# A change to a kernel

A Trainium2 kernel in raw Bass. Each change is traced through the code before it is run; then its result is given, and at the end why.

## The inputs

From the reference program:

~~~python
D_MODEL = 1024
BATCH = 1
SEQ = 512
DEPTH = 2
RET_HEADS = 4
RET_DK = 128
RET_DV = 128
RET_CHUNK = 128
ROPE_BASE = 10000.0
GDN_HEADS = 4
GDN_DK = 128
GDN_DV = 128
GDN_CHUNK = 64
SHORT_CONV = 4
RET_WIDTH = RET_HEADS * RET_DV
GDN_WIDTH = GDN_HEADS * GDN_DV
MIX0_OUT = RET_WIDTH + GDN_WIDTH
MIX0_SPLITS = (RET_HEADS * RET_DK, RET_HEADS * RET_DK, RET_WIDTH, RET_WIDTH,
               GDN_HEADS * GDN_DK, GDN_HEADS * GDN_DK, GDN_WIDTH, GDN_WIDTH,
               GDN_HEADS, GDN_HEADS)
MIX0_IN = sum(MIX0_SPLITS)
D_RNN = D_MODEL
LRU_BLOCKS = 8
LRU_BLOCK = D_RNN // LRU_BLOCKS
LRU_CONV = 4
LRU_C = 8.0
D_FF = ((8 * D_MODEL // 3 + 127) // 128) * 128
FFN_CONV = 3
EPS = 1e-6
N_EVEN = (DEPTH + 1) // 2
N_ODD = DEPTH // 2
HEAD_DIM = 64
SB_HEADS = 8
SWA_HEADS = 8
SWA_KV_HEADS = 2
WINDOW = 128
BLOCK = 128
D_FF_2 = 4 * D_MODEL
ROPE_THETA = 10000.0
NORM_EPS = 1e-6
N_BRANCHES = 2
SB_WIDTH = SB_HEADS * HEAD_DIM
SWA_Q_WIDTH = SWA_HEADS * HEAD_DIM
def setup_inputs(seed=0):
    out = dict(first_inputs(seed))
    for name, value in second_inputs(seed + 1).items():
        if name != "x":
            out[name + "_2"] = value
    return out
def setup_inputs(seed=0):
    import zlib
    import numpy as np
    out = dict(_drawn_inputs(seed))
    spreads = {}
    factors = {'gdn_out_gain': 4.845,
     'lru_b_a': 8.0,
     'lru_b_x': 8.0,
     'ffn_conv_b': 4.536,
     'mix_norm_g_2': 4.674,
     'q_norm_g_2': 8.0,
     'k_norm_g_2': 8.0,
     'sinks_2': 8.0}
    for name, (base, spread) in spreads.items():
        noise = np.random.default_rng([zlib.crc32(name.encode()), seed]).standard_normal(out[name].shape)
        drawn = base * np.exp(spread * noise) if base else spread * noise
        out[name] = __import__('jax').numpy.asarray(drawn.astype(out[name].dtype))
    for name, factor in factors.items():
        out[name] = (out[name] * factor).astype(out[name].dtype)
    return out
~~~

## The kernel

This version passes the check below. Parts that the changes do not touch are left out, as marked.

~~~python
import numpy as np
import concourse.bass as bass
import concourse.mybir as mybir
F32 = mybir.dt.float32
F32R = mybir.dt.float32r
BF16 = mybir.dt.bfloat16
ALU = mybir.AluOpType
ACT = mybir.ActivationFunctionType
AX = mybir.AxisListType
P = 128
T = 512
D = 1024
KT = D // P
TC = T // P
# ... lines 15 to 30 left out
PARTS = KT // 2
# ... lines 32 to 37 left out
    cols, at = {}, 0
# ... lines 39 to 56 left out
PAIRS = 4
def beside_pairs(layer):
    merges = [("merge", layer, m, gate) for m in range(KEPT_GATES) for gate in range(2)]
    units = [("pair", layer, 0, 3)] + [("pair", layer, 1, n) for n in (3, 0, 1, 2)]
    units += [("pair", layer, 2, n) for n in (0, 3, 1, 2)] + merges[:1]
    return units + [("pair", layer, 3, n) for n in (0, 3, 1, 2)] + merges[1:]
def unit_order():
    units = [("ba",)] + [("mix", hd, n) for hd in range(HEADS) for n in range(8)]
# ... lines 65 to 75 left out
    for layer in range(LAYERS2):
# ... lines 77 to 109 left out
    def mark(self, *event):
        self.n += 1
        self.plan[event] = self.n
        return self.sem, 1
    def at(self, *event):
        return self.sem, self.plan.get(event, 1)
    def now(self):
        return self.sem, self.n
# ... lines 118 to 120 left out
    def mark(self):
        return self.sem, 1
    def at(self, u):
        return self.sem, u + 1
class Arena:
    def __init__(self, nc, name, base):
        self.nc, self.name, self.at = nc, name, base
    def take(self, name, shape, dt=F32):
        size = int(np.prod(shape[1:])) * (2 if dt == BF16 else 4)
        t = self.nc.alloc_sbuf_tensor_at(f"{name}_{self.name}", shape, dt, offset=self.at)
        self.at += -(-size // 32) * 32
        return t
class Kernel:
    def __init__(self, nc, plans, wstream, w_vec, w_con, xT, out):
        self.nc = nc
        self.wstream, self.w_vec, self.w_con, self.xT, self.out = wstream, w_vec, w_con, xT, out
        self.pe_done = Done(nc.alloc_semaphore("pe_done"), plans.setdefault("pe", {}))
        self.act_done = Done(nc.alloc_semaphore("act_done"), plans.setdefault("act", {}))
# ... lines 139 to 162 left out
        self.y_hi = sbuf("y_hi", [P, KT, T], F32R)
# ... lines 164 to 171 left out
        self.rstd = sbuf("rstd", [P, T])
# ... lines 173 to 175 left out
        self.bank = [nc.alloc_psum_tensor(f"bank{b}", [P, T], F32) for b in range(8)]
        self.ident, self.ones, self.halves = (self.con[:, CON[n][0]:CON[n][0] + P] for n in ("ident", "ones", "halves"))
    def vcol(self, name, i=0, n=1):
        at = VEC[name] + i
        return self.vec[:, at:at + n]
    def const(self, name):
        at, w = CON[name]
        return self.w_con[:, at:at + w]
def mixer_memory(k):
    take = Arena(k.nc, "mix", k.base).take
# ... lines 186 to 196 left out
    k.mg, k.mrot, k.k_sq = [take(n, [P, T]) for n in ("g", "rot", "k_sq")]
# ... lines 198 to 208 left out
    take = Arena(k.nc, "lru", k.base).take
# ... lines 210 to 214 left out
def attention_memory(k):
    arena = Arena(k.nc, "att", k.base)
    take = arena.take
    k.kept, k.zeros = take("kept", [P, 2, T + 8]), take("zeros", [P, 8])
    k.id_b, k.mask_b = take("id_b", [P, P], BF16), take("mask_b", [P, 5 * P], BF16)
    k.cos64, k.sin64 = take("cos", [P, T]), take("sin", [P, T])
    k.both_gains = take("both_gains", [P, KT])
    k.gates = take("gates", [P, KEPT_GATES, 2, T])
    shared = arena.at
    k.ffn_mem[1] = ffn_memory(k, arena)
    k.ssum2, k.masks = take("ssum2", [P, T]), take("masks", [P, 4 * P])
# ... lines 226 to 232 stand in the diff
    k.wk = k.wq
    k.rot = Arena(k.nc, "att", k.ssum_at).take("rot", [P, T])
# ... lines 235 to 244 stand in the diff
    k.ffn_mem = {0: ffn_memory(k, Arena(k.nc, "ffn", k.base))}
    mixer_memory(k)
    lru_memory(k)
    attention_memory(k)
class Fill:
    def __init__(self, units, piece):
        self.units, self.piece, self.at = list(units), piece, 0
    def part(self, n=1):
        for _ in range(n):
            if self.at < PARTS * len(self.units):
                n_unit, at = divmod(self.at, PARTS)
                self.piece(n_unit, self.units[n_unit], at)
                self.at += 1
    def rest(self):
        self.part(PARTS * len(self.units) - self.at)
# ... lines 260 to 262 left out
def interleave(*tasks):
    order = sorted((first + (last - first) * (i + 1) / n, j)
                   for j, (_, n, first, last) in enumerate(tasks) for i in range(n))
    for _, j in order:
        next(tasks[j][0], None)
    for steps, *_ in tasks:
        assert next(steps, None) is None
ROWS = PAIRS * TC
STEP = 6
STICK_SLOTS = STEP * (ROWS + 1) + 1
PAIR_SLOTS = STEP * TC
PART_AT = (10, 22)
WINDOW_SLOTS = PAIR_SLOTS * (PAIRS - 1) + PART_AT[1] + 11
def filling(fill, parts):
    for _ in range(parts - 1):
# ... lines 278 to 286 stand in the diff
def ret_scores(k, j):
    b, at = ((2, 0), (3, 0), (5, 0), (5, 2 * P))[j]
# ... lines 289 to 294 stand in the diff
    return k.bank[2 + half][:, 0:seen_keys(i)]
def wq_sums(k):
# ... lines 297 to 305 stand in the diff
    return slice(half * 64, half * 64 + 64)
def by_tile(x):
    return x[:].rearrange("p (c i) -> p c i", c=TC)
def pe_program(k):
    pe, bank = k.nc.tensor, k.bank
    act_done, dve_done, unit_done, lo_done = k.act_done, k.dve_done, k.unit_done, k.lo_done
    mark = k.pe_done.mark
    emptied = {}
    def product(dst, slot, b, rh, rl, start, stop):
        wh = k.w_hi[:, slot, b * P:b * P + P]
        wl = k.w_lo[:, slot, b * P:b * P + P]
        pe.matmul(dst, wh, rh, start=start, stop=False)
        pe.matmul(dst, wh, rl, start=False, stop=False)
        return pe.matmul(dst, wl, rh, start=False, stop=stop)
    def blocks(u, b, ks, xh, xl, K, made=None):
        if ks[0] == 0:
            pe.wait_ge(*lo_done.at(u))
            if b in emptied:
                by, event = emptied[b]
                pe.wait_ge(*by.at(*event))
# ... lines 326 to 345 left out
    def wave_by_tile(names, xh, xl, event, made, lags, between=None):
        begun, rest = names[:len(lags)], names[len(lags):]
        for kk in range(KT):
            pe.wait_ge(*dve_done.at(*made(kk)))
            for name, lag in zip(begun, lags):
                if kk >= lag:
                    blocks(UNIT[name], BANK[name], [kk - lag], xh, xl, KT)
        if between:
            between()
        for name, lag in zip(begun, lags):
            if lag:
                blocks(UNIT[name], BANK[name], range(KT - lag, KT), xh, xl, KT)
# ... lines 358 to 360 left out
    def sum_squares(dst, src, stage):
        pe.wait_ge(*(k.pool_done if stage == ("ffn", 0) else dve_done).at("ssum", stage, KT - 1))
        pe.matmul(dst, k.ones, src[:], start=True, stop=True).then_inc(*mark("norm", stage))
# ... lines 364 to 378 left out
    def fill_piece(n, name, at):
        u = UNIT[name]
        blocks(u, BANK[name], range(2 * at, 2 * at + 2), k.x_hi, k.x_lo, KT)
        if at == PARTS - 1:
            emptied[BANK[name]] = (dve_done, ("fill", u))
    first = Fill([("mix", 0, n) for n in range(2, 8)], fill_piece)
    first.part(4)
    pe.wait_ge(*dve_done.at("ba"))
    for c in range(TC):
        mm = pe.transpose(ch(bank[3], c), ch(k.mrot, c), k.ident)
# ... lines 389 to 404 left out
    def mixer_head(hd, fill):
# ... lines 406 to 443 left out
        for lev in range(1, LEVELS):
# ... lines 445 to 449 left out
            for j in {5: (0, 1), 6: (2, 3)}.get(lev, ()):
                pe.wait_ge(*{0: dve_done.at("rope", hd), 1: dve_done.at("vb", hd), 2: dve_done.at("attn", hd),
# ... lines 452 to 470 left out
            if lev == 2:
# ... lines 472 to 474 left out
                mm.then_inc(*mark("v_t", hd))
# ... lines 476 to 482 left out
        for c in range(TC):
# ... lines 484 to 486 left out
            pe.matmul(bank[6][:, 0:P], ch(mk, c), k.state[:], start=True, stop=True).then_inc(*mark("ws", hd, c))
# ... lines 488 to 501 left out
            pe.matmul(bank[4][:, 0:P], ch(k.kt, c), k.vnew[:], start=True, stop=True).then_inc(*mark("kv", hd, c))
            pe.matmul(ch(bank[7], c), k.vnew[:], ch(k.dec, c), start=False, stop=True).then_inc(*mark("o", hd, c))
# ... lines 504 to 507 left out
    def mix_out_piece(n, name, at):
# ... lines 509 to 513 left out
        if third == 0:
            by, event = emptied[b]
            pe.wait_ge(*by.at(*event))
# ... lines 517 to 527 left out
    for hd in range(HEADS):
        if hd + 1 < HEADS:
            mixer_head(hd, Fill([("mix", hd + 1, n) for n in range(8)], fill_piece))
        else:
            mixer_head(hd, Fill([("mix_out", n) for n in range(6)], mix_out_piece))
    for b, by, event in ((2, act_done, ("o_root", HEADS - 1)), (3, act_done, ("ret_root", HEADS - 1)),
                         (4, dve_done, ("state", HEADS - 1, TC)), (5, act_done, ("wt", HEADS - 1)),
                         (6, dve_done, ("vnew", HEADS - 1, TC - 1)), (7, dve_done, ("o", HEADS - 1))):
        emptied[b] = (by, event)
    for i, kk in enumerate(LATE_Y):
        for m in range(KT):
# ... lines 539 to 543 left out
            if i == 0:
                by, event = emptied[b]
                pe.wait_ge(*by.at(*event))
            mm = product(bank[b][:], u % SPLIT, 2 * (m % 4) + i, k.y_hi[:, kk, :], k.y_lo[:, kk, :], i == 0, i == 1)
# ... lines 548 to 550 left out
    def conv_ffn(layer):
        stage = ("ffn", layer)
        for first, n in FF_GROUPS:
# ... lines 554 to 562 left out
            wave([("down", layer, first, m) for m in range(KT)], k.y_hi, k.y_lo, "added",
# ... lines 564 to 567 left out
    def lru_ax(half, four):
# ... lines 569 to 571 left out
        for n in range(4 * four, 4 * four + 4):
# ... lines 573 to 576 left out
            mm = product(bank[4 + n % 4][:], u % SPLIT, n, k.y_hi[:, m, :], k.y_lo[:, m, :], True, True)
# ... lines 578 to 597 left out
    wave_by_tile([("lru_out", m) for m in range(KT)], k.y_hi, k.y_lo, "added", lambda kk: ("lru_y", kk), (0, 0))
    conv_ffn(1)
    def final_sums():
        pe.wait_ge(*dve_done.at("ssum2", "final", KT - 1))
        pe.matmul(bank[7][:], k.ones, k.ssum[:], start=True, stop=True)
        pe.matmul(bank[6][:], k.ones, k.ssum2[:], start=True, stop=True).then_inc(*mark("norm", "final"))
    def stick(layer):
# ... lines 605 to 611 stand in the diff
        def logits(g):
            i = row_tile(g)
# ... lines 614 to 620 stand in the diff
            for half in range(2):
                pe.matmul(ch(z_view(k, half, i), i), k.id_b[:], k.mask_b[:, 0:P], start=False,
# ... lines 623 to 634 stand in the diff
            if g % TC == 0 and g > 0:
                pe.wait_ge(*dve_done.at("att_y", layer, g // TC - 1))
            pe.wait_ge(*act_done.at("stick_wT", layer, g, 1))
# ... lines 638 to 658 stand in the diff
            yield
            yield
    def window(layer):
        def sums(m):
            pe.wait_ge(*act_done.at("wq_sq", layer, m))
            if m > 0:
                pe.wait_ge(*act_done.at("pT", layer, m - 1, 0))
            for n in range(TC):
                mm = pe.matmul(wq_sums(k)[:, n, :], ch(k.sq, n), k.halves[:, 0:P:64], start=True, stop=True)
            mm.then_inc(*mark("wq_sum", layer, m))
        def scores(m, part):
# ... lines 670 to 673 left out
            if part == 1 and m + 1 < PAIRS:
# ... lines 675 to 681 left out
            for n in (2 * part, 2 * part + 1):
                before = max(n - 1, 0) * P
                to = (n % 2 + 1) * 2 * P
                for half in range(2):
                    r = head_rows(half)
                    mm = pe.matmul(bank[6 + half][:, to - (n + 1) * P + before:to], k.wq[r, n * P:n * P + P], k.wk_t[r, before:(n + 1) * P],
                                   start=False, stop=n % 2 == 1, skip_group_check=True)
            mm.then_inc(*mark("scores", layer, m, part))
        def turned(m, part):
            pe.wait_ge(*dve_done.at("probs", layer, m, part))
            for half in range(2):
                for j in range(4):
                    mm = pe.transpose(ch(bank[6 + half], j), ch(k.p_t[:, half], j), k.ident)
            mm.then_inc(*mark("pT", layer, m, part))
        def output(m, part):
# ... lines 697 to 699 left out
            for at, (key, first, last, to) in enumerate(blocks):
                for half in range(2):
                    r = slice(half * 64, half * 64 + 64)
                    mm = pe.matmul(bank[6][r, to:to + (last - first) * P], k.wvt[:, key, r],
# ... lines 704 to 706 left out
        for slot in window_slots():
            for m, at in slot:
                if at == norm_slot(m, SUMS_AT):
                    sums(m)
                for part in range(2):
                    if at == PART_AT[part]:
                        scores(m, part)
                    if at == PART_AT[part] + 6:
                        turned(m, part)
                    if at == PART_AT[part] + 9:
                        output(m, part)
            yield
    def attention(layer):
# ... lines 720 to 722 left out
        first = Fill([("pair", layer, 0, n) for n in range(3)], fill_piece)
# ... lines 724 to 726 left out
            pe.wait_ge(*act_done.at("scale", ("att", 1)))
        for c in range(TC):
            mm = pe.transpose(ch(bank[7], c), ch(k.wo, c), k.ident)
        mm.then_inc(*mark("wv_t", layer))
# ... lines 731 to 737 stand in the diff
            for gate in range(2 if m >= KEPT_GATES else 0):
                project(("merge", layer, m, gate), k.x_hi, k.x_lo, "gate")
            u = UNIT["merge", layer, m, 2]
# ... lines 741 to 747 stand in the diff
                             b % 4 == 0, b % 4 == 3)
            mm.then_inc(*unit_done.mark())
    for layer in range(LAYERS2):
# ... lines 751 to 755 left out
        for g in range(MLP_GROUPS):
# ... lines 757 to 763 left out
            wave([("mlp_down", layer, g, m) for m in range(KT)], k.y_hi, k.y_lo, "added",
                 lambda kk: ("mlp_y", layer, g, kk))
def act_program(k):
    act, bank, vcol = k.nc.scalar, k.bank, k.vcol
    pe_done, act_done, dve_done, unit_done = k.pe_done, k.act_done, k.dve_done, k.unit_done
    hi_done, mark, now = k.hi_done, act_done.mark, act_done.now
    def w_split():
# ... lines 771 to 776 left out
        act.activation(k.w_hi[:, u % SPLIT, :], k.raw[:, u % RAW, :], ACT.Copy).then_inc(*hi_done.mark())
# ... lines 778 to 782 left out
    def inverse_root(dst, src, scale, *event):
        act.activation(dst, src, ACT.Ln, scale=scale, bias=k.eps_col[:]).then_inc(*mark())
        act.wait_ge(*now())
        act.activation(dst, dst, ACT.Exp, scale=-0.5).then_inc(*mark(*event))
# ... lines 787 to 792 left out
    def next_x(stage, m, gain, both_gains=False):
        act.activation(k.x_hi[:, m, :], k.h[:, m, :], ACT.Copy, scale=gain).then_inc(*mark("x_hi", stage, m))
# ... lines 795 to 797 left out
        if both_gains:
            if m >= 2:
                act.wait_ge(*dve_done.at("ssum2", stage, m - 1))
            act.activation(k.rstd[:] if m > 0 else k.ssum2[:], k.h[:, m, :], ACT.Square,
                           scale=vcol("norm_final", m)).then_inc(*mark("h_sq2", stage, m))
    def down(units, stage=None, gain=None, gain_at=0, both_gains=False):
        for m, name in enumerate(units):
            act.wait_ge(*unit_done.at(UNIT[name]))
            w_split()
            if stage:
                act.wait_ge(*dve_done.at("added", UNIT[name]))
                next_x(stage, m, k.both_gains[:, m:m + 1] if both_gains else vcol(gain, gain_at + m), both_gains)
# ... lines 810 to 814 left out
    for m in range(KT):
# ... lines 816 to 818 left out
        next_x("mix", m, vcol("norm_mix", m))
# ... lines 820 to 825 left out
    def fill_piece(n, name, at):
        if at == PARTS - 1:
            w_split()
    def taps(hd, j):
        dst, w0 = (k.mq, k.mk, k.mv)[j][hd % 2], hd * 4 + j * 16
# ... lines 831 to 835 left out
        act.activation(dst[:], k.mpad[j][:, 3:], ACT.Copy, scale=vcol("gdn_conv", w0 + 3)).then_inc(*mark())
        for s in range(3):
            act.activation(k.taps[s], k.mpad[j][:, s:s + T], ACT.Copy,
                           scale=vcol("gdn_conv", w0 + s)).then_inc(*mark("taps", hd, j))
# ... lines 840 to 855 left out
    act.activation(k.neg_a[:], vcol("a_log", 0, HEADS), ACT.Exp).then_inc(*mark("neg_a"))
# ... lines 857 to 871 left out
    def norm_root(hd, which):
        dst, b = (k.k_sq[:], 7) if which == "k" else (k.q_sq, 5 if hd > 0 else 3)
        act.wait_ge(*pe_done.at(which + "_sum", hd))
        inverse_root(dst, bank[b][:], 1.0, which + "_root", hd)
    for which in "kqv":
# ... lines 877 to 879 left out
    for which in "kq":
        norm_root(0, which)
    first.rest()
    def mixer_head(hd, fill):
# ... lines 884 to 886 left out
        at = CON["ret_decay"][0] + hd * T
# ... lines 888 to 896 left out
        act.activation(k.vt_r[:], by_tile(bank[2]), ACT.Copy).then_inc(*mark("vr_t", hd))
        fill.part(share[1])
        fill.part(share[2])
        for lev in range(1, LEVELS):
            act.wait_ge(*pe_done.at("xs", hd, lev))
            act.activation(k.xs[:], bank[4][:], ACT.Copy).then_inc(*mark("xs", hd, lev))
# ... lines 903 to 913 left out
        act.activation(k.mv[hd % 2][:], bank[4][:], ACT.Copy).then_inc(*mark("us", hd))
        act.activation(k.mk[hd % 2][:], bank[5][:], ACT.Copy).then_inc(*mark("wt", hd))
        for c in range(TC):
            fill.part()
            if c == 0:
# ... lines 919 to 922 left out
                act.activation(k.mrot[:], bank[2][:], ACT.Copy).then_inc(*mark("ret", hd))
# ... lines 924 to 932 left out
        act.activation(k.y_hi[:, hd, :], k.mrot[:], ACT.Copy).then_inc(*mark("mix_y", hd))
        act.wait_ge(*dve_done.at("o", hd))
        act.activation(k.y_hi[:, hd + HEADS, :], k.mv[hd % 2][:], ACT.Copy).then_inc(*mark("mix_y", hd + HEADS))
# ... lines 936 to 945 left out
    def conv_ffn(layer, next_stage, next_gain, next_at):
        norm(("ffn", layer))
        pad, cv = k.ffn_mem[layer]
        for first, n in FF_GROUPS:
            for i in range(first, first + n):
                for j in range(2):
# ... lines 952 to 957 left out
                    act.activation(cv[j][:], pad[j][:, 2:], ACT.Identity, scale=vcol("ffn_conv", m * 3 + layer * 132 + 2),
                                   bias=vcol("ffn_conv_b", m + layer * 44)).then_inc(*mark("tap", layer, i, j))
# ... lines 960 to 963 left out
                act.activation(k.y_hi[:, i - first, :], cv[1][:], ACT.Copy).then_inc(*mark("ffn_y", layer, i))
# ... lines 965 to 968 left out
    act.activation(k.c8[:, 0, :], vcol("lru_lambda", 0, LRU_TILES), ACT.Abs).then_inc(*mark())
# ... lines 970 to 976 left out
    def lru_tap(m):
        act.wait_ge(*dve_done.at("pad", UNIT["lru_x", m]))
        act.activation(k.xr[:, m, :], k.lpad[m % 2][:, 3:], ACT.Identity, scale=vcol("lru_conv", m * 4 + 3),
                       bias=vcol("lru_conv_b", m)).then_inc(*mark("lru_tap", m))
    def lru_x_hi(m):
        act.wait_ge(*dve_done.at("lru_conv", m))
        act.activation(k.y_hi[:, m, :], k.xr[:, m, :], ACT.Copy).then_inc(*mark("lru_xr", m))
# ... lines 984 to 1024 left out
    def lru_y(m):
        act.wait_ge(*dve_done.at("lru_out", m))
        act.activation(k.y_hi[:, m, :], k.xr[:, m, :], ACT.Copy).then_inc(*mark("lru_y", m))
# ... lines 1028 to 1079 left out
    for dst, name in ((k.masks[:, 0:P], "sb_mask"), (k.masks[:, P:4 * P], "swa_mask"), (k.cos64[:], "cos64"), (k.sin64[:], "sin64")):
        act.dma_start(dst, k.const(name)).then_inc(k.att_loaded, 16)
# ... lines 1082 to 1084 left out
    act.wait_ge(*pe_done.at("norm", "final"))
    inverse_root(k.rstd[:], bank[7][:], 1.0 / D, "rstd", "final")
    act.wait_ge(*dve_done.at("scale_sq"))
    inverse_root(k.scale[:], k.scale[:], 1.0 / D, "scale", "final")
# ... lines 1089 to 1103 stand in the diff
                    seen = seen_keys(row_tile(g - 1))
# ... lines 1105 to 1115 stand in the diff
                    act.wait_ge(*pe_done.at("z", layer, g, half))
                    if g >= 1:
                        act.wait_ge(*pe_done.at("stick_wT", layer, g - 1, half))
                    z = z_view(k, half, row_tile(g))
                    act.activation(k.keep[:, half, 0:seen], z, ACT.Sigmoid, scale=-1.0).then_inc(*mark())
                    act.activation(k.stick_w[:, half, 0:seen], z,
                                   ACT.Sigmoid).then_inc(*mark("stick_keep", layer, g, half))
            yield
            yield
    def window(layer):
        def squares(m):
            act.wait_ge(*dve_done.at("fill", UNIT["pair", layer, m, 3]))
            act.activation(k.sq, k.lands[3][:], ACT.Square).then_inc(*mark("wq_sq", layer, m))
        def exps(m, part):
            act.wait_ge(*dve_done.at("max", layer, m, part))
            for half in range(2):
                for n in range(2):
                    act.activation(k.p_t[:, half, n * 2 * P:n * 2 * P + 2 * P], bank[6 + half][:, n * 2 * P:n * 2 * P + 2 * P],
                                   ACT.Exp, scale=k.rq[:, m % 2, 2 * part + n, half:half + 1],
                                   bias=k.st[:, 1, half, n:n + 1], accum_out=k.st[:, 2, half, n:n + 1]).then_inc(*mark())
            act.activation(k.st[:, 3], k.st[:, 0], ACT.Exp).then_inc(*mark("exps", layer, m, part))
        def mean(m):
            act.wait_ge(*pe_done.at("wq_sum", layer, m))
            act.activation(k.rq[:, m % 2], wq_sums(k), ACT.Copy, scale=1.0 / 64).then_inc(*mark("wq_mean", layer, m))
        def root(m):
            act.wait_ge(*act_done.at("wq_mean", layer, m))
            inverse_root(k.rq[:, m % 2], k.rq[:, m % 2], 1.0, "wq_root", layer, m)
        for slot in window_slots():
            for m, at in slot:
                if at == norm_slot(m, SQUARES_AT):
                    squares(m)
                if at == norm_slot(m, SUMS_AT):
                    mean(m)
                for part in range(2):
                    if at == PART_AT[part] + 1:
                        ln_exp_tables()
                        if m == 0 and part == 0:
                            root(0)
                        if part == 1 and m + 1 < PAIRS:
                            root(m + 1)
                        exps(m, part)
                        sigmoid_tables()
                    if at == PART_AT[part] + 6:
                        act.wait_ge(*pe_done.at("pT", layer, m, part))
                        for half in range(2):
                            act.activation(k.pT[:, half, :], bank[6 + half][:], ACT.Copy).then_inc(*mark("pT", layer, m, part))
                    if at == PART_AT[part] + 9:
                        act.wait_ge(*pe_done.at("wo", layer, m, part))
                        act.activation(part_of(k.y_hi, m, part), bank[6][:, 0:2 * P],
                                       ACT.Copy).then_inc(*mark("part_y", layer, m, part))
            yield
    def attention(layer):
# ... lines 1168 to 1170 left out
        first = Fill([("pair", layer, 0, n) for n in range(3)], fill_piece)
        act.wait_ge(*dve_done.at("fill", UNIT["kv", layer, 1]))
        act.activation(k.sq, k.wk[:], ACT.Square).then_inc(*mark("wk_sq", layer))
        act.wait_ge(*pe_done.at("wv_t", layer))
        act.activation(k.wvt[:], by_tile(bank[7]), ACT.Copy).then_inc(*mark("wvt", layer))
        first.part(4)
        act.wait_ge(*pe_done.at("wk_sum", layer))
        if layer == 0:
# ... lines 1179 to 1185 stand in the diff
            g = k.gates[:, m] if m < KEPT_GATES else k.g_t[:, j]
            for gate in range(2):
                u = UNIT["merge", layer, m, gate]
                if m >= KEPT_GATES:
# ... lines 1190 to 1196 left out
            act.activation(k.m_hi[:, m, :], g[:, 0, :], ACT.Copy).then_inc(*mark("merged_hi", layer, m))
    for layer in range(LAYERS2):
# ... lines 1199 to 1202 left out
        for g in range(MLP_GROUPS):
            for i in range(KT):
# ... lines 1205 to 1210 left out
                act.activation(k.y_hi[:, i, :], k.rel[:, j, :], ACT.Copy).then_inc(*mark("mlp_y", layer, g, i))
# ... lines 1212 to 1220 left out
def dve_program(k):
    dve, bank, vcol = k.nc.vector, k.bank, k.vcol
    pe_done, act_done, dve_done, unit_done = k.pe_done, k.act_done, k.dve_done, k.unit_done
    mark, now = dve_done.mark, dve_done.now
    def w_low():
        u = k.next_lo
        if u >= N_UNITS:
            return
        dve.wait_ge(*k.hi_done.at(u))
        dve.tensor_tensor(k.w_lo[:, u % SPLIT, :], k.raw[:, u % RAW, :], k.w_hi[:, u % SPLIT, :].bitcast(F32),
                          ALU.subtract).then_inc(*k.lo_done.mark())
        k.next_lo += 1
    def next_x(stage, m, gain, both_gains=False):
# ... lines 1234 to 1241 left out
        if m > 0 and both_gains:
            dve.wait_ge(*act_done.at("h_sq2", stage, m))
            dve.tensor_tensor(k.ssum2[:], k.ssum2[:], k.rstd[:], ALU.add).then_inc(*mark("ssum2", stage, m))
    def norm(stage):
        dve.wait_ge(*act_done.at("scale", stage))
    def scaled(dst, src, *event):
        return dve.tensor_tensor(dst, src, k.scale[:], ALU.mult).then_inc(*mark(*event))
    def down(units, stage=None, gain=None, gain_at=0, both_gains=False):
        for m, name in enumerate(units):
# ... lines 1251 to 1253 left out
            w_low()
            if stage:
                next_x(stage, m, k.both_gains[:, m:m + 1] if both_gains else vcol(gain, gain_at + m), both_gains)
    dve.memset(k.eps_col[:], EPS).then_inc(*mark("eps"))
    dve.wait_ge(k.gain_loaded, 16)
    for m in range(KT):
        if m in FIRST_SPLITS:
            w_low()
        dve.wait_ge(k.x_loaded[m], 16)
        next_x("mix", m, vcol("norm_mix", m))
    dve.wait_ge(k.vec_loaded, 16)
    w_low()
    w_low()
# ... lines 1267 to 1269 left out
    def fill_piece(n, name, at):
# ... lines 1271 to 1331 left out
    def rope(x, rot, hd):
        dve.wait_ge(*now())
        dve.tensor_tensor(rot[0:64, :], x[64:128, :], k.sin128[64:128, :], ALU.mult).then_inc(*mark())
        dve.wait_ge(*now())
        dve.tensor_tensor(rot[64:128, :], x[0:64, :], k.sin128[0:64, :], ALU.mult).then_inc(*mark())
        dve.wait_ge(*now())
        dve.tensor_tensor(x[:], x[:], k.cos128[:], ALU.mult).then_inc(*mark())
        dve.wait_ge(*now())
        dve.tensor_tensor(x[:], x[:], rot[:], ALU.add).then_inc(*mark("rope", hd))
    def mixer_head(hd, fill):
# ... lines 1342 to 1344 left out
        big_u, um, inv, invT, rot = k.decb, k.um, k.inv, k.invT, k.mrot
# ... lines 1346 to 1354 left out
        dve.tensor_tensor(by_tile(k.dec), by_tile(k.dec), every_tile(k.tri_le[:, None, :]), ALU.mult).then_inc(*mark())
# ... lines 1356 to 1358 left out
        dve.tensor_tensor(by_tile(um), by_tile(big_u), every_tile(k.levels[:, 0:1, :]), ALU.mult).then_inc(*mark("um", hd, 0))
# ... lines 1360 to 1367 left out
        for lev in range(1, LEVELS):
# ... lines 1369 to 1390 left out
            if lev == 4:
                dve.wait_ge(*pe_done.at("v_t", hd))
# ... lines 1393 to 1397 left out
        for c in range(TC):
            dve.wait_ge(*act_done.at("us", hd))
            dve.wait_ge(*pe_done.at("ws", hd, c))
            dve.tensor_tensor(k.vnew[:], ch(us, c), bank[6][:, 0:P], ALU.subtract).then_inc(*mark("vnew", hd, c))
# ... lines 1402 to 1408 left out
            if c == 2:
                dve.wait_ge(*act_done.at("ret_root", hd))
                dve.tensor_tensor(rot[:], rot[:], k.rstd[:], ALU.mult).then_inc(*mark("ret_scaled", hd))
            if c == 3:
                dve.wait_ge(*dve_done.at("ret_scaled", hd))
                dve.tensor_tensor(rot[:], rot[:], g_r[:], ALU.mult).then_inc(*mark("ret", hd))
# ... lines 1415 to 1420 left out
        dve.scalar_tensor_tensor(us[:], bank[7][:], vcol("gdn_gain"), k.rstd[:], ALU.mult, ALU.mult).then_inc(*mark())
# ... lines 1422 to 1430 left out
    def mix_out_piece(n, name, at):
        m, third = divmod(n * PARTS + at, 3)
        if third == 2:
            dve.wait_ge(*(unit_done.at(UNIT[name]) if at == PARTS - 1 else pe_done.at("mix_begun", m)))
# ... lines 1435 to 1482 left out
    for j, name in enumerate(("lru_b_a", "lru_b_x")):
        dve.tensor_scalar(k.half_b[:, j, :], vcol(name, 0, LRU_TILES), 0.5, None, ALU.mult).then_inc(*mark())
    dve.tensor_scalar(k.c8[:, 1, :], vcol("lru_lambda", 0, LRU_TILES), -1.0, 0.0, ALU.mult, ALU.max).then_inc(*mark())
# ... lines 1486 to 1554 left out
    w_low()
# ... lines 1556 to 1578 left out
    dve.tensor_tensor(k.both_gains[:], vcol("norm_final", 0, KT), vcol("mix_norm2", 0, KT), ALU.mult).then_inc(*mark("both_gains"))
# ... lines 1580 to 1583 left out
    dve.tensor_copy(k.id_b[:], k.ident).then_inc(*mark())
# ... lines 1585 to 1587 left out
    dve.wait_ge(*act_done.at("rstd", "final"))
    dve.tensor_tensor(k.scale[:], k.rstd[:], k.rstd[:], ALU.mult).then_inc(*mark())
# ... lines 1590 to 1592 left out
    dve.tensor_tensor(k.scale[:], k.scale[:], k.rstd[:], ALU.mult).then_inc(*mark("scale_final"))
    dve.wait_ge(*now())
    def h_final(kks):
        for kk in kks:
            dve.scalar_tensor_tensor(k.h[:, kk, :], k.h[:, kk, :], vcol("norm_final", kk), k.rstd[:], ALU.mult,
                                     ALU.mult).then_inc(*mark("h_final"))
    def queries_and_keys(layer, pair):
        at = (layer, pair)
        dve.wait_ge(*dve_done.at("fill", UNIT["pair", layer, pair, 1]))
        dve.tensor_copy(k.aq[:], k.lands[0][:]).then_inc(*mark())
        dve.tensor_copy(k.ak[:], k.lands[1][:]).then_inc(*mark("qk", *at))
    def stick(layer):
        def scan(g, half):
            seen = seen_keys(row_tile(g))
            dve.wait_ge(*act_done.at("stick_keep", layer, g, half))
            if g > 0:
                dve.wait_ge(*k.pool_done.at("stick_w", layer, g - 1, half))
            dve.tensor_tensor_scan(k.kept[:, half, T - seen:T][:, ::-1], k.keep[:, half, 0:seen][:, ::-1],
                                   k.zeros[:, 0:1].to_broadcast([P, seen]), 1.0, ALU.mult,
                                   ALU.add).then_inc(*mark("kept", layer, g, half))
        for g in range(ROWS + 2):
            if 1 <= g <= ROWS:
                scan(g - 1, 1)
            if g % TC == 0 and 0 < g < ROWS:
                queries_and_keys(layer, g // TC)
            yield
            if g > 1 and (g - 1) % TC == 0:
                pair = (g - 1) // TC - 1
                dve.wait_ge(*act_done.at("att_y", layer, pair))
                dve.tensor_tensor(k.y_lo[:, pair, :], bank[5][:], k.y_hi[:, pair, :].bitcast(F32),
                                  ALU.subtract).then_inc(*mark("att_y", layer, pair))
            yield
            yield
            yield
            yield
            if g < ROWS:
                scan(g, 0)
            yield
# ... lines 1631 to 1660 stand in the diff
            return k.vec[:, at:at + 5:4].rearrange("p (h o) -> p h o", o=1).to_broadcast([P, 2, 2])
        def offsets(m, part):
            rq = k.rq[:, m % 2, 2 * part:2 * part + 2, :].rearrange("p n h -> p h n")
            dve.wait_ge(*now())
# ... lines 1665 to 1669 left out
        def probabilities(m, part):
            dve.wait_ge(*act_done.at("exps", layer, m, part))
            dve.tensor_tensor(k.st[:, 4], k.st[:, 2], k.st[:, 3], ALU.add).then_inc(*mark())
            dve.wait_ge(*now())
            dve.reciprocal(k.st[:, 4], k.st[:, 4]).then_inc(*mark())
            dve.wait_ge(*now())
            for half in range(2):
# ... lines 1677 to 1686 stand in the diff
                        dve.wait_ge(*pe_done.at("scores", layer, m, part))
                        for half in range(2):
                            dve.tensor_reduce(k.st[:, 0, half], bank[6 + half][:].rearrange("p (n s) -> p n s", n=2), AX.X,
# ... lines 1690 to 1693 left out
                    if at == PART_AT[part] + 3:
                        probabilities(m, part)
                    if at == PART_AT[part] + 10:
                        dve.wait_ge(*act_done.at("part_y", layer, m, part))
                        mm = dve.tensor_tensor(part_of(k.y_lo, m, part), bank[6][:, 0:2 * P],
# ... lines 1699 to 1707 stand in the diff
            if name[0] == "merge":
                dst, factor = k.gates[:, name[2], name[3], :], 1.0
            elif name[0] == "kv":
                dst, factor = (k.wk, k.wo)[name[2]], 1.0
            else:
# ... lines 1713 to 1730 stand in the diff
            g = k.gates[:, m] if m < KEPT_GATES else k.g_t[:, j]
            for gate in range(2 if m >= KEPT_GATES else 0):
                u = UNIT["merge", layer, m, gate]
                dve.wait_ge(*unit_done.at(u))
                scaled(g[:, gate, :], bank[BANK["merge", layer, m, gate]][:], "gate", u)
                w_low()
# ... lines 1737 to 1742 left out
            w_low()
# ... lines 1744 to 1746 left out
    for layer in range(LAYERS2):
# ... lines 1748 to 1751 left out
        for g in range(MLP_GROUPS):
            for i in range(KT):
# ... lines 1754 to 1757 left out
                w_low()
                dve.wait_ge(*act_done.at("mlp_y", layer, g, i))
                dve.tensor_tensor(k.y_lo[:, i, :], k.rel[:, j, :], k.y_hi[:, i, :].bitcast(F32),
# ... lines 1761 to 1766 left out
def sp_program(k):
# ... lines 1768 to 1781 left out
    for dst, name in ((k.tri_le, "tri_le"), (k.cos128, "cos128"), (k.sin128, "sin128"), (k.levels, "levels")):
        sp.dma_start(dst[:], k.const(name)).then_inc(k.mix_loaded, 16)
# ... lines 1784 to 1786 left out
def pool_program(k):
    pool, pe_done, dve_done, mark, now = k.nc.gpsimd, k.pe_done, k.dve_done, k.pool_done.mark, k.pool_done.now
    def conv(hd, j, sums=range(3)):
        dst = (k.mq, k.mk, k.mv)[j][hd % 2]
        pool.wait_ge(*k.act_done.at("taps", hd, j))
        for s in sums:
            pool.wait_ge(*now())
            pool.tensor_tensor(dst[:], dst[:], k.taps[s], ALU.add).then_inc(*mark("conv", hd, j))
    def mask(hd, lev):
# ... lines 1796 to 1798 left out
        pool.tensor_tensor(by_tile(k.um), by_tile(k.decb), k.levels[:, lev:lev + 1, :].to_broadcast([P, TC, P]),
# ... lines 1800 to 1820 left out
    for layer in range(LAYERS2):
        for g in range(ROWS):
            seen = seen_keys(row_tile(g))
            for half in range(2):
                w = k.stick_w[:, half, 0:seen]
                pool.wait_ge(*dve_done.at("kept", layer, g, half))
                pool.tensor_tensor(w, w, k.kept[:, half, T - seen + 1:T + 1],
                                   ALU.mult).then_inc(*mark("stick_w", layer, g, half))
# ... lines 1829 to 1846 left out
    units = {}
# ... lines 1848 to 1857 left out
    for layer in range(2):
# ... lines 1859 to 1868 left out
    for half in range(2):
# ... lines 1870 to 1874 left out
    for layer in range(LAYERS2):
# ... lines 1876 to 1896 left out
    units = unit_arrays(a)
    return np.stack([units[name] for name in ORDER])
def pack_vectors(a):
# ... lines 1900 to 1908 left out
    parts = [("norm_mix", cols(a["norm_mix"])), ("norm_ffn", cols(a["norm_ffn"])),
# ... lines 1910 to 1958 left out
def kernel(**inputs):
# ... lines 1960 to 1963 left out
    args = [nc.dram_tensor(name, x.shape, F32, kind="ExternalInput").ap() for name, x in arrays.items()]
    args.append(nc.dram_tensor("outT", (P, KT, T), F32, kind="ExternalOutput").ap())
# ... lines 1966 to 1968 left out
~~~

## The check

Each version is built for the chip and then run in the instruction-level simulator with its race detector on. The run must end, and the outputs must be finite and agree with the reference within bounds. A version can fail by a data race, a semaphore race, a deadlock, NaN or inf, wrong values, a read of memory that it has not written, or a refusal by the build. The simulator fills memory that was never written with NaN and refuses most reads of bytes that still belong to an earlier tile.

## Change 1, to the kernel above

~~~diff
--- before.py
+++ after.py
@@ -226,7 +226,7 @@
     arena.at = shared
     k.lands = [take(n, [P, T]) for n in ("land_q", "land_k", "land_v", "land_w")]
     k.aq = take("q", [P, T])
-    k.vt = take("vt", [P, TC, P])
+    k.vt = take("vt", [P, 2, TC, P])
     k.stick_w, k.keep = take("stick_w", [P, 2, T]), take("keep", [P, 2, T])
     k.stick_wT = take("stick_wT", [P, 2, T])
     k.wq, k.wo = [take(n, [P, T]) for n in ("wq", "wo")]
@@ -235,10 +235,10 @@
     k.wvt = take("wvt", [P, TC, P])
     k.p_t, k.pT = take("p_t", [P, 2, T]), take("pT", [P, 2, T])
     k.st, k.rq = take("st", [P, 5, 2, 2]), take("rq", [P, 2, TC, 2])
+    k.ak, k.wk_t = take("ak", [P, T]), take("wk_t", [P, T])
     arena.at = shared
     k.g_t = take("g_t", [P, 2, 2, T])
     k.m_hi, k.m_lo = take("m_hi", [P, KT, T], F32R), take("m_lo", [P, KT, T], F32R)
-    k.ak, k.wk_t = take("ak", [P, T]), take("wk_t", [P, T])
     arena.at = shared
     k.rel = take("rel", [P, 2, T])
 def memory(k):
@@ -278,9 +278,13 @@
         fill.part()
         yield
     fill.part()
-def layer_tasks(stick, window, fill):
-    return ((stick, STICK_SLOTS, 0, STICK_SLOTS / WINDOW_SLOTS), (window, WINDOW_SLOTS, 0, 1),
-            (filling(fill, len(fill.units) * PARTS), len(fill.units) * PARTS, 0, 1))
+SPLIT_LAG, EVICT_LAG, LOW_LAG = 1, 1, 4
+def layer_tasks(stick, window, *fills):
+    tasks = [(stick, STICK_SLOTS, 0, STICK_SLOTS / WINDOW_SLOTS), (window, WINDOW_SLOTS, 0, 1)]
+    for fill, lag in fills:
+        parts = len(fill.units) * PARTS
+        tasks.append((filling(fill, parts), parts, lag / parts, (parts + lag) / parts))
+    return tasks
 def window_slots():
     for t in range(WINDOW_SLOTS):
         yield [(m, t - PAIR_SLOTS * m) for m in range(PAIRS)]
@@ -289,6 +293,8 @@
     return k.bank[b][:, at:at + T - j * P]
 def seen_keys(i):
     return (i + 1) * P
+def turned_bank(k, half):
+    return k.bank[4 - half]
 def row_tile(g):
     return TC - 1 - g % TC
 def z_view(k, half, i):
@@ -297,9 +303,9 @@
     return k.bank[7][:, 0:2 * TC].rearrange("p (n h) -> p n h", n=TC)
 def part_of(y, m, part):
     return y[:, m + 4, part * 2 * P:part * 2 * P + 2 * P]
-SQUARES_AT, SUMS_AT = 16, 19
+SQUARES_AT, SUMS_AT = 16, 18
 def norm_slot(m, at):
-    return at - 12 if m == 0 else at - PAIR_SLOTS
+    return at - 10 if m == 0 else at - PAIR_SLOTS
 def ch(x, c):
     return x[:, c * P:c * P + P]
 def head_rows(half):
@@ -605,7 +611,7 @@
         def values(pair):
             pe.wait_ge(*dve_done.at("fill", UNIT["pair", layer, pair, 2]))
             if pair > 0:
-                pe.wait_ge(*act_done.at("stick_wT", layer, pair * TC - 1, 1))
+                pe.wait_ge(*act_done.at("stick_wT", layer, pair * TC - 1, 0))
             for c in range(TC):
                 mm = pe.transpose(ch(bank[4], c), ch(k.lands[2], c), k.ident)
             mm.then_inc(*mark("v_t", layer, pair))
@@ -614,7 +620,7 @@
             if g % TC == 0:
                 pe.wait_ge(*dve_done.at("qk", layer, g // TC))
             if g > 0:
-                pe.wait_ge(*act_done.at("stick_keep", layer, g - 1, 1))
+                pe.wait_ge(*act_done.at("stick_wT", layer, g - 1, 1))
             for half in range(2):
                 r = head_rows(half)
                 pe.matmul(z_view(k, half, i), k.aq[r, i * P:i * P + P], k.ak[r, 0:seen_keys(i)], start=True, stop=False)
@@ -623,12 +629,10 @@
                           stop=True).then_inc(*mark("z", layer, g, half))
         def turned(g, half):
             pe.wait_ge(*k.pool_done.at("stick_w", layer, g, half))
-            if half == 1:
-                pe.wait_ge(*act_done.at("stick_wT", layer, g, 0))
-            else:
-                pe.wait_ge(*(act_done.at("stick_wT", layer, g - 1, 1) if g % TC else act_done.at("vt", layer, g // TC)))
+            if half == 0:
+                pe.wait_ge(*(act_done.at("stick_wT", layer, g - 1, 0) if g % TC else act_done.at("vt", layer, g // TC)))
             for s in range(row_tile(g) + 1):
-                mm = pe.transpose(ch(bank[4], s), ch(k.stick_w[:, half], s), k.ident)
+                mm = pe.transpose(ch(turned_bank(k, half), s), ch(k.stick_w[:, half], s), k.ident)
             mm.then_inc(*mark("stick_wT", layer, g, half))
         def output(g):
             i = row_tile(g)
@@ -638,21 +642,21 @@
             for s in range(i + 1):
                 for half in range(2):
                     r = slice(half * 64, half * 64 + 64)
-                    mm = pe.matmul(bank[5][r, i * P:i * P + P], k.vt[:, s, r], ch(k.stick_wT[:, half], s), start=s == 0,
+                    mm = pe.matmul(bank[5][r, i * P:i * P + P], k.vt[:, g // TC % 2, s, r], ch(k.stick_wT[:, half], s), start=s == 0,
                                    stop=s == i)
             mm.then_inc(*mark("att_o", layer, g))
         for g in range(ROWS + 2):
             if g >= 2:
                 output(g - 2)
-            if (g - 1) % TC == 0 and g - 1 < ROWS:
-                values((g - 1) // TC)
             yield
             if 1 <= g <= ROWS:
                 turned(g - 1, 0)
             yield
-            yield
             if 1 <= g <= ROWS:
                 turned(g - 1, 1)
+            yield
+            if g % TC == 0 and g < ROWS:
+                values(g // TC)
             yield
             if g < ROWS:
                 logits(g)
@@ -731,7 +735,7 @@
         pe.wait_ge(*act_done.at("wk_sq", layer))
         pe.matmul(bank[6][:], k.halves, k.sq, start=True, stop=True).then_inc(*mark("wk_sum", layer))
         first.rest()
-        interleave(*layer_tasks(stick(layer), window(layer), Fill(beside_pairs(layer), fill_piece)))
+        interleave(*layer_tasks(stick(layer), window(layer), (Fill(beside_pairs(layer), fill_piece), 0)))
     def merge(layer):
         for m in range(KT):
             j = m % 2
@@ -741,7 +745,7 @@
             pe.wait_ge(*lo_done.at(u))
             if m >= 2:
                 pe.wait_ge(*dve_done.at("merged", layer, m - 2))
-            for b in range(KT):
+            for b in (0, 1, 2, 4, 5, 6, 3, 7):
                 if m == 0:
                     pe.wait_ge(*(dve_done.at("att_y", layer, b) if b < 4 else dve_done.at("part_y", layer, b - 4, 1)))
                 mm = product(bank[2 + 2 * j + b // 4][:], u % SPLIT, b, k.y_hi[:, b, :], k.y_lo[:, b, :],
@@ -1089,15 +1093,10 @@
     def stick(layer):
         sigmoid_tables()
         for g in range(ROWS + 2):
-            if g >= 1 and (g - 1) % TC == 0:
-                pair = (g - 1) // TC
-                if pair > 0:
-                    act.wait_ge(*pe_done.at("att_o", layer, g - 2))
-                if pair < PAIRS:
-                    act.wait_ge(*pe_done.at("v_t", layer, pair))
-                    act.activation(k.vt[:], by_tile(bank[4]), ACT.Copy).then_inc(*mark("vt", layer, pair))
-                if pair > 0:
-                    act.activation(k.y_hi[:, pair - 1, :], bank[5][:], ACT.Copy).then_inc(*mark("att_y", layer, pair - 1))
+            if g > 1 and (g - 1) % TC == 0:
+                pair = (g - 1) // TC - 1
+                act.wait_ge(*pe_done.at("att_o", layer, g - 2))
+                act.activation(k.y_hi[:, pair, :], bank[5][:], ACT.Copy).then_inc(*mark("att_y", layer, pair))
             yield
             for half in range(2):
                 if 1 <= g <= ROWS:
@@ -1105,11 +1104,14 @@
                     act.wait_ge(*pe_done.at("stick_wT", layer, g - 1, half))
                     if g >= 2:
                         act.wait_ge(*pe_done.at("att_o", layer, g - 2))
-                    act.activation(k.stick_wT[:, half, 0:seen], bank[4][:, 0:seen],
+                    act.activation(k.stick_wT[:, half, 0:seen], turned_bank(k, half)[:, 0:seen],
                                    ACT.Copy).then_inc(*mark("stick_wT", layer, g - 1, half))
                 yield
-                if half == 0:
-                    yield
+            if g % TC == 0 and g < ROWS:
+                pair = g // TC
+                act.wait_ge(*pe_done.at("v_t", layer, pair))
+                act.activation(k.vt[:, pair % 2], by_tile(bank[4]), ACT.Copy).then_inc(*mark("vt", layer, pair))
+            yield
             for half in range(2):
                 if g < ROWS:
                     seen = seen_keys(row_tile(g))
@@ -1179,7 +1181,7 @@
             act.wait_ge(*dve_done.at("h_final"))
         inverse_root(k.rstd[:], bank[6][:], 1.0 / 64, "wk_root", layer)
         first.rest()
-        interleave(*layer_tasks(stick(layer), window(layer), Fill(beside_pairs(layer), fill_piece)))
+        interleave(*layer_tasks(stick(layer), window(layer), (Fill(beside_pairs(layer), fill_piece), SPLIT_LAG)))
     def merge(layer):
         for m in range(KT):
             j = m % 2
@@ -1631,30 +1633,30 @@
     def rope(dst, rot, *event):
         for a in range(0, P, 64):
             lo, hi = slice(a, a + 32), slice(a + 32, a + 64)
-            dve.wait_ge(*now())
-            dve.tensor_tensor(rot[lo, :], dst[hi, :], k.sin64[hi, :], ALU.mult).then_inc(*mark())
-            dve.wait_ge(*now())
-            dve.tensor_tensor(rot[hi, :], dst[lo, :], k.sin64[lo, :], ALU.mult).then_inc(*mark())
-            yield
+            for to, by in ((lo, hi), (hi, lo)):
+                dve.wait_ge(*now())
+                dve.tensor_tensor(rot[to, :], dst[by, :], k.sin64[by, :], ALU.mult).then_inc(*mark())
+                yield
         dve.wait_ge(*now())
         dve.tensor_tensor(dst[:], dst[:], k.cos64[:], ALU.mult).then_inc(*mark())
+        yield
         dve.wait_ge(*now())
         dve.tensor_tensor(dst[:], dst[:], rot[:], ALU.add).then_inc(*mark(*event))
         yield
+    def keys(layer):
+        dve.wait_ge(*act_done.at("wk_root", layer))
+        dve.wait_ge(*now())
+        dve.scalar_tensor_tensor(k.wk[:], k.wk[:], vcol("k_gain2", layer), k.rstd[:], ALU.mult,
+                                 ALU.mult).then_inc(*mark())
+        for _ in rope(k.wk, k.rot):
+            pass
+        dve.wait_ge(*now())
+        dve.tensor_scalar(k.wk_t[:], k.wk[:], 0.125, None, ALU.mult).then_inc(*mark("wk", layer))
     def window(layer):
-        def keys():
-            dve.wait_ge(*act_done.at("wk_root", layer))
-            dve.wait_ge(*now())
-            dve.scalar_tensor_tensor(k.wk[:], k.wk[:], vcol("k_gain2", layer), k.rstd[:], ALU.mult,
-                                     ALU.mult).then_inc(*mark())
-            yield
-            yield from rope(k.wk, k.rot)
-            dve.wait_ge(*now())
-            dve.tensor_scalar(k.wk_t[:], k.wk[:], 0.125, None, ALU.mult).then_inc(*mark("wk", layer))
-            yield
         def queries(m):
             dve.wait_ge(*now())
             dve.tensor_scalar(k.wq[:], k.lands[3][:], vcol("q_gain2", layer), None, ALU.mult).then_inc(*mark())
+            yield
             yield from rope(k.wq, k.rot, "wq", layer, m)
         def sinks(m):
             at = VEC["sinks2"] + layer * 8 + m
@@ -1677,10 +1679,10 @@
                 for n in range(2):
                     p = k.p_t[:, half, n * 2 * P:n * 2 * P + 2 * P]
                     dve.tensor_scalar(p, p, k.st[:, 4, half, n:n + 1], None, ALU.mult).then_inc(*mark("probs", layer, m, part))
-        turning = keys()
+        turning = iter(())
         for slot in window_slots():
             for m, at in slot:
-                if at == PART_AT[0] - 4:
+                if at == (6 if m == 0 else 1):
                     turning = queries(m)
                 for part in range(2):
                     if at == PART_AT[part] + 1:
@@ -1699,9 +1701,17 @@
                                                part_of(k.y_hi, m, part).bitcast(F32), ALU.subtract)
                         mm.then_inc(*mark("part_y", layer, m, part))
             next(turning, None)
+            if slot[1][1] < 0:
+                next(turning, None)
             yield
     def attention(layer):
+        def low_piece(n, name, at):
+            if at == PARTS - 1:
+                w_low()
         def fill_piece(n, name, at):
+            evicted(n, name, at)
+            low_piece(n, name, at)
+        def evicted(n, name, at):
             if at < PARTS - 1:
                 return
             u = UNIT[name]
@@ -1713,18 +1723,21 @@
                 dst, factor = k.lands[name[3]], 0.125 if name[3] == 0 else 1.0
                 if name[2] > 0 and name[3] == 2:
                     dve.wait_ge(*pe_done.at("v_t", layer, name[2] - 1))
+                if name[2] > 0 and name[3] == 3:
+                    dve.wait_ge(*act_done.at("wq_sq", layer, name[2] - 1))
             dve.wait_ge(*unit_done.at(u))
             dve.scalar_tensor_tensor(dst if name[0] == "merge" else dst[:], bank[BANK[name]][:], factor, k.scale[:], ALU.mult,
                                      ALU.mult).then_inc(*mark("fill", u))
-            w_low()
         first = Fill([("kv", layer, n) for n in range(2)] + [("pair", layer, 0, n) for n in range(3)], fill_piece)
         first.part(8)
         if layer == 0:
             h_final(range(KT))
         first.part(8)
         queries_and_keys(layer, 0)
+        keys(layer)
         first.rest()
-        interleave(*layer_tasks(stick(layer), window(layer), Fill(beside_pairs(layer), fill_piece)))
+        interleave(*layer_tasks(stick(layer), window(layer), (Fill(beside_pairs(layer), evicted), EVICT_LAG),
+                                (Fill(beside_pairs(layer), low_piece), LOW_LAG)))
     def merge(layer):
         for m in range(KT):
             j = m % 2
~~~

### Trace

1. Hunks in order.
- Memory: `vt` becomes [P,2,TC,P]; `ak`, `wk_t` move behind `rq`.
- `layer_tasks` takes (fill, lag) pairs, with lags 1, 1 and 4.
- `turned_bank` sends half 0 to bank 4 and half 1 to bank 3.
- Window: squares and sums move to slots 6 and 8 for m=0, and to 24m-8 and 24m-6 otherwise.
- PE: new waits in `values`, `logits` and `turned`; `output` reads `vt[pair%2]`; `values` moves earlier. `merge` takes b as 0,1,2,4,5,6,3,7.
- ACT: the `vt` copy moves to the iteration with g%TC==0; eviction uses `turned_bank`.
- DVE: `rope` yields more often, `keys` runs before the interleave, `queries` starts at 6 or 1, `fill_piece` is split in two, and a `wq_sq` wait is added.

2. Bytes from `shared`: lands 8192, q 2048, vt 4096, stick_w/keep/stick_wT 12288, wq/wo 4096, wvt 2048, p_t/pT 8192. That makes 40960. Then st takes 96 and rq 64, so `ak` starts at 41120. The merge arena holds g_t 8192 plus m_hi/m_lo 32768 = 40960. Is `ak` or `wk_t` under m_lo? No, by 160 bytes. The end moves from 45056 to 45216, which is small growth.

3. Bank 3 now holds z(g,1) and turned(g,1). Can `turned(g,1)` overwrite z before ACT has read it? It waits for pool `stick_w(g,1)`, which waits for DVE `kept(g,1)`, which waits for ACT `stick_keep(g,1)`, the last read of z. In the other direction, `logits(g)` waits for `act_done.at("stick_wT", layer, g - 1, 1)`, the eviction of bank 3. That mark also follows stick_keep(g-1,*), which frees bank 2. Both directions are ordered.

4. Bank 4. values(0) waits for the DVE fill of pair 0 unit 2, behind DVE's earlier evictions. turned(0,0) waits for vt(0). turned(1,0) waits for stick_wT(0,0). values(1), at g=4, waits for stick_wT(3,0), and turned(4,0) waits for vt(1). values(3) falls at g=12, and g=16 is excluded by `g < ROWS`. The bank has one owner at a time.

5. `vt[pair%2]`: at g=8 the ACT copy overwrites pair 0's half. The same iteration has already waited for att_o(6), past row 3, the last reader. output(3) at g=5 still reads vt[0], while vt(1) went to vt[1] at g=4. output(g) waits for stick_wT(g,1), which ACT marks after the vt it needs.

6. Yields per trip. PE: after output, turned 0, turned 1, values, then two after logits: six. ACT: after att_y, after each half, after vt, then two: six. Segments align as 1, 2, 3, 4. Trip 17, segment 0 gives output(15) on PE and att_y(3) on ACT. DVE's att_y(3) comes on the additional `next` in the assertion, in an unchanged generator.

7. A cycle among the new waits? In trip g, turned(g-1,0) needs kept(g-1,0) from trip g-1, segment 5. turned(g-1,1) needs scan(g-1,1) at segment 0. logits needs ACT segment 2. output(4) at trip 6 needs DVE att_y(0) at trip 5, which needs ACT att_y(0) at trip 5, which needs att_o(3) at PE trip 5. All of these point backwards.

8. `keys` now waits for `wk_root` before `first.rest()`. wk_root needs wk_sum, which needs wk_sq, which needs fill kv 1, already emitted by the first `part(8)`. In layer 0 it also needs h_final, emitted before. `wk` is `wq`; wk_t is computed before queries(0) overwrites wq. `rstd` has its h_final readers ordered before wk_root. This closes on the printed lines; PE's parts before wk_sum are left out.

9. `queries`: one step, four rope halves, cos, add = seven nexts. m=0 starts at slot 6 with two per slot, so it ends in slot 9, before scores at 10. m=1 runs in slots 25 to 31, before 34. Can it overwrite wq under scores(0,1), slot 22? DVE waited for those scores at slot 23. Both rope inputs use rows `by`, the same quadrant.

10. Land_w: evicting pair 1 unit 3 must follow ACT's square of pair 0. The added `act_done.at("wq_sq", ...)` wait closes it. queries(0) reads it at slot 6, time 7/105. `sq`: squares(1) at slot 16 comes after ACT's mean(0), which waited for wq_sum(0). Bank 7: sums(1) at slot 18 waits for pT(0,0), slot 16.

11. Fill timing depends on KEPT_GATES=K, which is left out. There are 13+2K units, so N=4(13+2K). With K=4, N=84:
- p0n3 is evicted at 5/84=.060, before queries(0) at .067.
- p1n1 at 17/84=.202, before queries_and_keys(1) at 25/105=.238.
- p3n1 at 53/84=.631, before .695.
- PE ends p3n2 at 56/84=.667, before values(3) at 76/105=.724.
- p3n3 at .583 falls after queries(2) at .476.

With K=3, N=76, p3n1 comes at .697, after .695, and DVE would wait for its own later mark. The old code needed 52/N<.695, so K is 3 or more. The printed lines do not separate 3 from 4. This remains the one open hazard, a deadlock.

12. w_low with lag 4: unit v's call comes at part 4v+8 and PE starts unit v+SPLIT at 4(v+SPLIT)+1. SPLIT of 2 or more holds; its value is left out. Both DVE fills have their own Fill object and n nexts each. The low piece follows ACT's split at lag 1.

13. Merge, m=0: b=4 starts bank 3 before att_y(3) is awaited. Is stick_wT(15,1) out of bank 3? PE itself waited for it in output(15). Bank 5 is reused at m=1, after b=3 has waited for DVE att_y(3). Starts fall on b=0 and 4, stops on 3 and 7, each first or last in its bank. The y tiles have their own waits.

14. Weighing: the riskiest access is turned(g,1) into bank 3, closed by the stick_keep, kept, stick_w chain on one side and by the logits wait on stick_wT(g-1,1) on the other. No printed line gives a race or a wrong value. What could fail first is a build-order deadlock if KEPT_GATES were 3. The forecast is a pass, with that reserve.

Verdict before the run: it passes the check (chance of passing: 72 in 100).

### Result

The version passed the check. It also gave the right result on a Trainium2 chip.

## Why change 1 passed

A near version failed with a data race:

~~~text
RaceCondition: Single-core race (core 0)
WRITE(rq_att_155) without proper synchronization with prior op READ(ak_att_159) which is PE instruction #5526, but this WRITE is only synchronized with PE instructions through #5519.
Prior Instruction I-7706 :  PE Matmult wait:S[act_done]>=543 out=[dt.float32@bank2_set:[[512, 128], [1, 384]]] in=[dt.float32@ak_att_159_set:[[512, 64], [1, 384]], dt.float32@q_att_143_set+256:[[512, 64], [1, 128]]] start_tensor_calc=True stop_tensor_calc=False tile_size=(64, 128) tile_position=(0, 0) 
[cut]
~~~

From that version to this one:

~~~diff
--- before.py
+++ after.py
@@ -236,8 +236,8 @@
     k.p_t, k.pT = take("p_t", [P, 2, T]), take("pT", [P, 2, T])
     k.st, k.rq = take("st", [P, 5, 2, 2]), take("rq", [P, 2, TC, 2])
+    k.ak, k.wk_t = take("ak", [P, T]), take("wk_t", [P, T])
     arena.at = shared
     k.g_t = take("g_t", [P, 2, 2, T])
     k.m_hi, k.m_lo = take("m_hi", [P, KT, T], F32R), take("m_lo", [P, KT, T], F32R)
-    k.ak, k.wk_t = take("ak", [P, T]), take("wk_t", [P, T])
     arena.at = shared
     k.rel = take("rel", [P, 2, T])
~~~

The place most likely to break is memory reuse in the attention arena. Arenas that restart at `shared` overlay one another, so only byte sums keep live tiles apart.

Doubling `vt` adds 2048 bytes. The stick/window tiles through `pT` then fill 40960 bytes from `shared`; `st` takes 40960 to 41056 and `rq` 41056 to 41120. In the near version `ak` still followed `m_lo`. There `g_t` (8192) and `m_hi`/`m_lo` (32768) also end at 40960, so `ak` held 40960 to 43008, on top of both small tiles.

Its message shows this: a write of `rq_att_155` unordered with a PE read of `ak_att_159`. The read has 384 keys and query offset 256, which is row tile 2, half 0: `logits(g)` with g % 4 = 1, and `logits(1)` if the writer is the one named next. The writer is likely the ACT `mean(0)`; the message is cut. That write waits for `wq_sum`, which PE issues before `logits(1)`, and for no later stick logits, since the code treats the tiles as separate.

This version takes `k.ak, k.wk_t` right after `rq`, at 41120, clear of `rq` and 160 bytes past `m_lo`. In the kernel before the change, `vt` was 2048 bytes and `rq` ended at 39072, below 40960, which protected `ak`.

The deciding rule, that overlapping live bytes need an order, comes from the code's offsets and the message. This version also gave the right result on the chip.

The trace in hindsight. The forecast was right. Step 2 decided it: its sums put `ak` at 41120, behind `rq` and past `m_lo`. It asked only about `m_lo` and never said that the grown `vt` would push `st` and `rq` onto the old place of `ak`. Step 14 named bank 3 as the riskiest access, while the near version's fault lay in SBUF placement. No step that the forecast rested on proved false; step 1 has one slip, since the squares for m > 0 were already at 24m-8 and do not move.

Step 8 rested in part on unseen PE parts, step 11 on `KEPT_GATES` and step 12 on `SPLIT`. The pass settles step 11's doubt: with 3 kept gates, 53/76 = .697 falls after 73/105 = .695 and DVE would wait on its own later mark, so the value is not 3. The lag in step 12 also held.

To carry over. When a tile grows in an arena whose start is reused by other groups, recompute the offset of every tile behind it and compare it with each tile of the other groups that is live at the same time.
